# A change to a kernel

A Trainium2 kernel in raw Bass. Each change is traced through the code before it is run; then its result is given, and at the end why.

## The inputs

From the reference program:

~~~python
D_MODEL = 1024
BATCH = 1
SEQ = 256
DEPTH = 2
CHUNK = 64
N_A = DEPTH // 2
N_B = DEPTH - N_A
N_DENSE = (DEPTH + 1) // 2
N_MOE = DEPTH // 2
GMLP_CHUNK = 128
A_FFN = 6 * D_MODEL
A_HALF = A_FFN // 2
A_GROUPS = 8
A_GROUP_DIM = A_HALF // A_GROUPS
B_HEAD_DIM = 64
B_HEADS = D_MODEL // B_HEAD_DIM
Q_BLOCK = 128
D_FF = ((8 * D_MODEL // 3 + 255) // 256) * 256
N_EXPERTS = 8
TOP_K = 2
D_EXPERT = 7 * D_MODEL // 2
RMS_EPS = 1e-6
NEG_INF = -1e30
HEAD_DIM = 64
ROT_DIM = HEAD_DIM // 4
ROPE_THETA = 500000.0
DIL_GROUPS = ((128, 1), (512, 4), (2048, 16))
HEADS_PER_DIL_GROUP = 2
N_HEADS_A = len(DIL_GROUPS) * HEADS_PER_DIL_GROUP
N_HEADS_B = 6
N_HEADS_M = 4
MOBA_BLOCK = 256
MOBA_TOPK = 3
MOBA_Q_CHUNK = 32
N_MEM = 256
D_FF_2 = 4 * D_MODEL
N_BRANCH = 3
WIDTH_A = N_HEADS_A * HEAD_DIM
WIDTH_A_OUT = HEADS_PER_DIL_GROUP * HEAD_DIM
WIDTH_B = N_HEADS_B * HEAD_DIM
WIDTH_M = N_HEADS_M * HEAD_DIM
D_IN = 3 * WIDTH_A + 3 * WIDTH_B + WIDTH_M + N_BRANCH * D_MODEL
def setup_inputs(seed=0):
    out = dict(first_inputs(seed))
    for name, value in second_inputs(seed + 1).items():
        if name != "x":
            out[name + "_2"] = value
    return out
def setup_inputs(seed=0):
    import zlib
    import numpy as np
    out = dict(_drawn_inputs(seed))
    spreads = {}
    factors = {'a_v_norm_g': 3.173,
     'kv_norm_g': 8.0,
     'kv_b_f': 3.658,
     'k_norm_g': 3.925,
     'b_norm_g': 4.478,
     'q_norm_g': 8.0,
     'norm_mix_2': 3.945,
     'norm_mem_2': 8.0}
    for name, (base, spread) in spreads.items():
        noise = np.random.default_rng([zlib.crc32(name.encode()), seed]).standard_normal(out[name].shape)
        drawn = base * np.exp(spread * noise) if base else spread * noise
        out[name] = jnp.asarray(drawn.astype(out[name].dtype))
    for name, factor in factors.items():
        out[name] = (out[name] * factor).astype(out[name].dtype)
    return out
~~~

## The kernel

This version passes the check below. Parts that the changes do not touch are left out, as marked.

~~~python
from contextlib import ExitStack
import concourse.bass as bass
from concourse import mybir
F32 = mybir.dt.float32
F32R = mybir.dt.float32r
BF16 = mybir.dt.bfloat16
I32 = mybir.dt.int32
U32 = mybir.dt.uint32
ALU = mybir.AluOpType
ACT = mybir.ActivationFunctionType
AX = mybir.AxisListType
P = 128
S = 256
NT = S // P
D = 1024
KC = D // P
BANK = 512
EPS = 1e-6
DEPTH = 2
HD = 64
# ... lines 21 to 26 left out
HEADS = D // HD
N_EXP = 8
D_EXP = 3584
NS = D_EXP // BANK
SLOTS = P
# ... lines 32 to 39 left out
ROT = 8
UNIT = 2048
# ... lines 42 to 44 left out
C_ID, C_TRI, C_IOTA, C_ONES, C_COS = 0, 128, 256, 384, 640
# ... lines 46 to 49 left out
G_M = 40
G_K, G_Q, G_BF, G_L = 48, 49, 50, 51
N_SML = G_L + DEPTH * 3 * KC
# ... lines 53 to 99 left out
T_NUM, T_BANK, T_PREV = {}, {}, {}
def number_fills():
    last = [None, None]
    for where, keys in (("first", T_FIRST), ("layer", T_LAYER)):
        if where == "layer":
            last = [None, None]
        for n, k in enumerate(keys):
            bank = k[-1] % 2
# ... lines 108 to 132 left out
    return keys + [("dn", N_STEP - 1, i) for i in range(2)]
EXPERT = expert_units()
N_EU = len(EXPERT)
# ... lines 136 to 141 stand in the diff
    for t in range(NT):
        n = 8 // (t + 1)
        for h0 in range(0, HEADS, n):
# ... lines 145 to 171 left out
N_I1, N_I2 = len(ITEMS1), len(ITEMS2)
def program(nc, x, mem, cst_d, masks_d, sml_d, gv_d, gfin_d, a_w_spatial, kv_f, m_w_router, w_first, w_expert,
            w_layer, out):
    ctx = ExitStack()
    with ctx:
        def sb(name, shape, dt=F32):
# ... lines 178 to 188 stand in the diff
        t_lo = sb("t_lo", [P, KC, S], F32R)
# ... lines 190 to 197 stand in the diff
        maskb = sb("maskb", [P, N_MASK, P], BF16)
        wf2 = sb("wf2", [P, KC, 2 * HEADS], F32R)
        wr2 = wf2[:, :, 0:2 * N_EXP]
        ss = sb("ss", [P, NT])
        var = sb("var", [P, 2 * HEADS])
# ... lines 203 to 210 left out
        ident = cst[:, C_ID:C_ID + P]
        tri = cst[:, C_TRI:C_TRI + P]
        iota = cst[:, C_IOTA:C_IOTA + P]
# ... lines 214 to 217 left out
        def slab(n, width=NT * D, at=0):
            return arena[:, n * NT * D + at:n * NT * D + at + width]
# ... lines 220 to 227 left out
        gate_t = slab(3).rearrange("p (t n) -> p t n", t=NT)
        sq_t = slab(4).rearrange("p (t n) -> p t n", t=NT)
        k_more = slab(5).rearrange("p (h n) -> p h n", h=KC)
        fz, fa, fe, ncum = [qz[:, i, :] for i in range(4)]
        wf = kT[:, 0, 0:KC * HEADS].rearrange("p (k n) -> p k n", k=KC)
# ... lines 233 to 242 stand in the diff
        mif = slab(1, NT * 8, at=D + 48).rearrange("p (t n) -> p t n", t=NT)
        gw = slab(1, NT * 4, at=D + 64).rearrange("p (t n) -> p t n", t=NT)
        one1 = slab(1, NT * 8, at=D + 80).rearrange("p (t n) -> p t n", t=NT)
        chosen = slab(1, NT * 8, at=D + 96).rearrange("p (t n) -> p t n", t=NT)
        gate1 = slab(1, NT * 8, at=D + 112).rearrange("p (t n) -> p t n", t=NT)
        gate2 = slab(1, NT * 8, at=D + 128).rearrange("p (t n) -> p t n", t=NT)
        gates = slab(1, NT * 16, at=D + 144).rearrange("p (t n) -> p t n", t=NT)
        place = slab(1, NT * 16, at=D + 176).rearrange("p (t n) -> p t n", t=NT)
# ... lines 251 to 257 left out
        Y = ctx.enter_context(nc.psum_tensor("Y", [P, 4, BANK], F32))
        U = ctx.enter_context(nc.psum_tensor("U", [P, 2, BANK], F32))
        T = ctx.enter_context(nc.psum_tensor("T", [P, 2, BANK], F32))
# ... lines 261 to 263 left out
        pT_sb = pr[:, :, :].rearrange("p a n -> p (a n)")
        def pair(n):
            return [U[:, t, :] for t in range(NT)] if n % 2 == 0 else [Y[:, t, :] for t in range(NT)]
# ... lines 267 to 274 stand in the diff
            return ("in", NQ + GATES[b // 2]), b % 2
        s_const = sem("s_const")
# ... lines 277 to 282 left out
        s_mask = sem("s_mask")
        s_wsp = sem("s_wsp")
# ... lines 285 to 291 stand in the diff
        s_bf = sem("s_bf")
        loaded = [sem(f"loaded{i}") for i in range(RING)]
# ... lines 294 to 310 left out
        h_done = sem("h_done")
# ... lines 312 to 319 left out
        l_filled = sem("l_filled")
# ... lines 321 to 341 left out
        e_loaded = [sem(f"e_loaded{i}") for i in range(E_RAW)]
        e_hi = sem("e_hi")
# ... lines 344 to 350 stand in the diff
        e_turn = sem("e_turn")
        e_comb = sem("e_comb")
        e_silu = sem("e_silu")
        e_hid = sem("e_hid")
# ... lines 355 to 360 stand in the diff
        e_pass = sem("e_pass")
        s_out = sem("s_out")
# ... lines 363 to 387 left out
        def h_no(stage, t, l=None):
            n = H_STAGE[stage] * NT + t + 1
            return n if l is None else l * (2 * NT) + n
# ... lines 391 to 406 left out
        def late(key, t):
            return rsn[:, LATE[key], t:t + 1]
# ... lines 409 to 411 left out
        def item_no(i, l=None):
            return i + 1 if l is None else l * N_I2 + N_I1 + i + 1
# ... lines 414 to 425 left out
        def _(sp):
            sp.dma_start(ident, cst_d[:, C_ID:C_ID + P]).then_inc(s_const, 16)
            sp.dma_start(sml[:, :], sml_d).then_inc(s_const, 16)
            sp.dma_start(h[:, 0, :], x[0, 0:P, :]).then_inc(s_x[0], 16)
            half = slice(0, UNIT // 2)
            sp.dma_start(raw[:, 0, half], w_first[0, :, half]).then_inc(s_half, 16)
            half = slice(UNIT // 2, UNIT)
            sp.dma_start(raw[:, 0, half], w_first[0, :, half]).then_inc(loaded[0], 16)
            for u in range(1, N_FIRST):
                if u == 1:
                    sp.dma_start(h[:, 1, :], x[0, P:S, :]).then_inc(s_x[1], 16)
# ... lines 437 to 441 left out
            npass = sp.alloc_register("npass")
# ... lines 443 to 451 left out
            passes = sp.value_load(npass_i[0:1, 0:1], min_val=1, max_val=2)
            units = sp.snap(passes * N_EU + E_RAW)
            sp.wait_ge(e_lo, units)
            for l in range(DEPTH):
                for u in range(N_FIRST, N_FIRST + N_LAYER):
                    if u == N_FIRST + RING:
                        sp.wait_ge(h_done, h_no("X", 1, l))
# ... lines 459 to 461 left out
            for t in range(NT):
                sp.wait_ge(xr_ready, xr_no("O") + DEPTH * 2 + t + 1)
                sp.dma_start(out[0, t * P:(t + 1) * P, :], xr[:, t, :]).then_inc(s_out, 16)
            sp.wait_ge(s_out, NT * 16)
        @block.gpsimd
        def _(pool):
# ... lines 468 to 472 left out
            pool.dma_start(wf, kv_f.rearrange("(kc p) n -> p kc n", p=P)).then_inc(s_wf, 16)
            pool.dma_start(wr, m_w_router[0].rearrange("(kc p) n -> p kc n", p=P)).then_inc(s_wr, 16)
            pool.memset(qz[HD:HD + 1, :, :], 1.0).then_inc(s_zero, 1)
# ... lines 476 to 482 stand in the diff
        @block.scalar
        def _(act):
            at = [0]
            def hi(u, l=None):
# ... lines 487 to 492 left out
                act.activation(w_hi[:, s, :], raw[:, s, :], ACT.Copy).then_inc(hi_ready, 1)
# ... lines 494 to 503 left out
            def split_rows(name, dest, gain, l=None, groups=4, start=0):
                for g in range(start, groups):
                    act.wait_ge(t_filled, filled((name, g), l))
                    b = T_BANK[name, g]
                    t, k0, tok = token_tile(g)
                    if gain is None:
                        last = act.activation(dest[:, k0:k0 + 4, tok], T[:, b, :].rearrange("p (k n) -> p k n", k=4), ACT.Copy)
                    else:
                        for i in range(4):
                            last = act.activation(dest[:, k0 + i, tok], T[:, b, i * P:(i + 1) * P], ACT.Copy,
                                                  scale=gain[:, k0 + i:k0 + i + 1])
# ... lines 515 to 591 left out
            for n, (landed, signal) in enumerate(((s_half, half_hi), (loaded[0], hi_ready))):
                half = slice(n * UNIT // 2, (n + 1) * UNIT // 2)
                act.wait_ge(landed, 16)
                act.activation(w_hi[:, 0, half], raw[:, 0, half], ACT.Copy).then_inc(signal, 1)
# ... lines 596 to 603 left out
            def spatial():
                for j in range(1, NT * A_GROUPS, 2):
                    t, g = j // A_GROUPS, j % A_GROUPS
                    act.wait_ge(t_filled, filled(("sp", j)))
                    act.activation(v_a[:, t, g * A_GD:(g + 1) * A_GD], T[:, T_BANK["sp", j], 0:A_GD], ACT.Identity,
                                   bias=sml[:, G_BT + g:G_BT + g + 1]).then_inc(sp_a, 1)
# ... lines 610 to 616 left out
            def evac_part(key, banks):
                name, c = key
                dest = {"kv": (k_t, v_t), "bi": (q_t, gate_t)}[name][c // 2]
# ... lines 620 to 627 left out
            act.activation(fe[0:HEADS, :], fa[0:HEADS, :], ACT.Exp).then_inc(f_e, 1)
            ahead(("bi", 0, 0))
            act.wait_ge(f_z, 2)
            act.activation(fe[0:HEADS, :], fa[0:HEADS, :], ACT.Ln).then_inc(f_e, 1)
            root("K", 2 * HEADS)
            evac_part(QKVG[2], pair(2))
            def odd_heads(name, dest, g, gain):
                act.wait_ge(t_filled, filled((name, g)))
                act.activation(dest(g, 1), turned_heads(name, g, 1), ACT.Copy, scale=gain[HD:P, :]).then_inc(odd_done, 1)
# ... lines 637 to 652 left out
            def beside1(i):
                if i in (-1, 2):
                    evac_part(*{-1: (QKVG[5], pair(0)), 2: (QKVG[6], side)}[i])
                if i == 4:
                    act.wait_ge(bi_tile0, 1)
                    act.activation(gate_t[:, 0, BANK:2 * BANK], side[0], ACT.Sigmoid,
                                   scale=late("KV", 0)).then_inc(gate_tile0, 1)
                if AHEAD1[i + 1]:
                    ahead(AHEAD1[i + 1])
            softmax(ITEMS1, beside1)
            ahead(("bi", 3, 1))
# ... lines 664 to 698 stand in the diff
                k = 0
                def e_hi_next():
                    nonlocal k
                    s = unit_slot(k)
                    act.wait_ge(e_loaded[k % E_RAW], ld + (k // E_RAW + 1) * 16)
                    act.wait_ge(e_used, base + (k + 1))
                    act.activation(w_hi[:, s, :], e_raw(k), ACT.Copy).then_inc(e_hi, 1)
                    k += 1
# ... lines 707 to 718 stand in the diff
                        e_ahead(EU["up", g, 0])
                        act.wait_ge(e_used, base + (EU["dn", g - 2, 1] + 1 + RING))
                        output()
                    e_ahead(EU["up", g, 3])
                    act.wait_ge(e_used, base + (EU["up", g, 3] + 1 + RING))
                    if g >= 1:
                        act.wait_ge(e_hid, step0 + g)
                    act.activation(gu[:, 0, :], U[:, 0, :], ACT.Silu).then_inc(e_silu, 1)
                    if g >= 1:
                        e_ahead(EU["dn", g - 1, 1])
# ... lines 729 to 736 stand in the diff
            passes = act.value_load(npass_i[0:1, 0:1], min_val=1, max_val=2)
            act.wait_ge(e_used, passes * N_EU + RING)
            output()
            for l in range(DEPTH):
# ... lines 741 to 774 left out
                act.activation(t_hi[:, 0:4, P:S], T[:, 0, :].rearrange("p (k n) -> p k n", k=4), ACT.Copy).then_inc(t_split, 1)
                act.wait_ge(t_filled, filled(("oT2", 3), l))
                act.activation(t_hi[:, 4:6, P:S], T[:, 1, 0:S].rearrange("p (k n) -> p k n", k=2), ACT.Copy).then_inc(t_split, 1)
# ... lines 778 to 786 left out
            for t in range(NT):
                act.wait_ge(n_var, norm_no("X") + DEPTH * 3 + t)
                act.activation(sd[:, t:t + 1], var[:, t:t + 1], ACT.Sqrt).then_inc(n_sd, 1)
        @block.vector
        def _(dve):
# ... lines 792 to 797 left out
            def lo(u, l=None):
                s = unit_slot(u)
                dve.wait_ge(hi_ready, u + 1 if l is None else l * N_LAYER + (u + 1))
                dve.tensor_tensor(w_lo[:, s, :], raw[:, s, :], w_hi[:, s, :].bitcast(F32), ALU.subtract).then_inc(lo_ready, 1)
# ... lines 802 to 830 left out
            def split_rows(name, hi_d, lo_d, gain, l=None, groups=4, start=0):
                for g in range(start, groups):
                    dve.wait_ge(t_split, split((name, g), l))
                    b = T_BANK[name, g]
                    t, k0, tok = token_tile(g)
# ... lines 836 to 897 left out
            def add_tile(t):
                for n in range(2):
                    hs = h[:, t, n * BANK:(n + 1) * BANK]
                    last = dve.tensor_tensor(hs, hs, Y[:, 2 * t + n, :], ALU.add)
                return last
# ... lines 903 to 931 left out
            for n, (rounded, signal) in enumerate(((half_hi, half_lo), (hi_ready, lo_ready))):
                half = slice(n * UNIT // 2, (n + 1) * UNIT // 2)
# ... lines 934 to 1022 left out
            dve.tensor_tensor(fz[0:HEADS, :], T[0:HEADS, 0, 0:S], fe[0:HEADS, :], ALU.mult).then_inc(t_done, 1)
# ... lines 1024 to 1026 left out
            dve.tensor_tensor(fa[0:HEADS, :], fe[0:HEADS, :], fz[0:HEADS, :], ALU.min).then_inc(f_z, 1)
            dve.wait_ge(s_wr, 16)
            order(dve.tensor_copy(wr2[:, :, 0:N_EXP], wr))
            dve.tensor_tensor(wr2[:, :, N_EXP:2 * N_EXP], wr, wr2[:, :, 0:N_EXP].bitcast(F32),
                              ALU.subtract).then_inc(r_wr, 1)
            dve.wait_ge(f_e, 1)
            dve.tensor_scalar(fa[0:HEADS, :], fe[0:HEADS, :], 1.0, None, ALU.add).then_inc(f_z, 1)
# ... lines 1034 to 1037 left out
            dve.tensor_tensor_scan(ncum[0:HEADS, :], ones2[0:HEADS, :], fa[0:HEADS, :], 0.0, ALU.mult, ALU.subtract).then_inc(ncum_ready, 1)
            def even_heads(name, dest, g, gain):
                dve.wait_ge(t_filled, filled((name, g)))
                dve.tensor_scalar(dest(g, 0), turned_heads(name, g, 0), gain[0:HD, :], None, ALU.mult).then_inc(t_done, 1)
# ... lines 1042 to 1058 left out
            def output_gate(t):
                dve.tensor_tensor(xr[:, t, :], xr[:, t, :], gate_t[:, t, :], ALU.mult).then_inc(xr_ready, 1)
            def finish1(t):
                over_sums(t, HEADS).then_inc(o_done, 1)
# ... lines 1063 to 1078 left out
            add_tile(0).then_inc(h_done, 1)
            split_rows("nM", x_hi, x_lo, gains(G_M), groups=2)
            dve.wait_ge(unit_used, used(("bo", 3)))
            add_tile(1).then_inc(h_done, 1)
            ahead(("bo", 3))
            after_h("B")
# ... lines 1085 to 1091 stand in the diff
            order(dve.tensor_tensor(lg, U[:, :, 0:N_EXP], lg, ALU.add))
            for t in range(NT):
                last = dve.max(mx8[:, t, :], lg[:, t, :])
# ... lines 1095 to 1102 left out
            for t in range(NT):
                last = dve.scalar_tensor_tensor(chosen[:, t, :], iota8, mif[:, t, 1:2], one1[:, t, :], ALU.is_equal, ALU.add)
            last.then_inc(r_chosen, 1)
            for t in range(NT):
# ... lines 1107 to 1121 stand in the diff
            order(dve.tensor_scalar(most[:, 1:2], most[:, 0:1], SLOTS + 0.5, 1.0, ALU.is_gt, ALU.add))
            dve.tensor_copy(npass_i[:, :], most[:, 1:2]).then_inc(r_done, 1)
            order(dve.scalar_tensor_tensor(place[:, :, 0:N_EXP], U[:, :, 16:16 + N_EXP], 1.0, chosen, ALU.add, ALU.mult))
            order(dve.tensor_scalar(place[:, :, 0:N_EXP], place[:, :, 0:N_EXP], -1.0, None, ALU.add))
# ... lines 1126 to 1129 left out
            order(dve.tensor_tensor(gw[:, :, 3:4], gw[:, :, 1:2], gw[:, :, 2:3], ALU.mult))
            for t in range(NT):
                dve.tensor_scalar(gate1[:, t, :], iota8, mif[:, t, 0:1], gw[:, t, 2:3], ALU.is_equal, ALU.mult)
# ... lines 1133 to 1159 stand in the diff
                    nonlocal k
                    s = unit_slot(k)
                    dve.wait_ge(e_hi, base + (k + 1))
                    dve.tensor_tensor(w_lo[:, s, :], e_raw(k), w_hi[:, s, :].bitcast(F32), ALU.subtract).then_inc(e_lo, 1)
                    k += 1
# ... lines 1165 to 1176 stand in the diff
                    if g >= 1:
                        e_ahead(EU["dn", g - 1, 1])
                    dve.wait_ge(e_thi, step0 + (g + 1))
                    sl = slice(4 * (g % 2), 4 * (g % 2) + 4)
                    dve.tensor_tensor(t_lo[:, sl, 0:SLOTS], T[:, g % 2, :].rearrange("p (k n) -> p k n", k=4),
# ... lines 1182 to 1202 stand in the diff
                    while at[0] < u:
                        lo(at[0], l)
                        at[0] += 1
                lo_until(N_FIRST + AHEAD - 1)
# ... lines 1207 to 1218 stand in the diff
                ahead(("in", 0, 0), l)
                row_scale(h, "X", l)
                ahead(("in", 1, 1), l)
                split_rows("nMem", t_hi, t_lo, layer_gain(l, 1), l, groups=2)
# ... lines 1223 to 1228 left out
                for t in range(NT):
# ... lines 1230 to 1232 left out
                    shape = [P, 2, 12, ROT]
# ... lines 1234 to 1265 left out
                for g, n in ((2, 4), (3, 2)):
                    dve.wait_ge(t_split, split(("oT2", g), l))
                    k = slice(4 * (g - 2), 4 * (g - 2) + n)
                    dve.tensor_tensor(t_lo[:, k, P:S], T[:, g % 2, 0:n * P].rearrange("p (k n) -> p k n", k=n),
                                      t_hi[:, k, P:S].bitcast(F32), ALU.subtract).then_inc(t_done, 1)
# ... lines 1271 to 1284 left out
                def all_branches(t):
                    branch_sums(1, t)
                    dve.wait_ge(branch, pj_no(1, t, l))
                    dve.tensor_tensor(xr[:, t, :], xr[:, t, :], gat[:, t, D:2 * D], ALU.add).then_inc(xr_ready, 1)
# ... lines 1289 to 1323 left out
        def _(pe):
            def products(acc, a_hi, a_lo, b_hi, b_lo, first, last):
                pe.matmul(acc, a_hi, b_hi, start=first, stop=False)
                pe.matmul(acc, a_lo, b_hi, start=False, stop=False)
                return pe.matmul(acc, a_hi, b_lo, start=False, stop=last)
# ... lines 1329 to 1352 left out
            def up_tile(key, hf, t, banks, a_hi, a_lo, in_halves=False):
                s = unit_slot(UNITS[(*key, hf)])
                for q in range(4):
                    if in_halves and q == 2:
                        pe.wait_ge(lo_ready, 1)
                    kc = 4 * hf + q
                    w = slice(q * BANK, (q + 1) * BANK)
                    tok = slice(t * P, (t + 1) * P)
# ... lines 1361 to 1363 left out
            def up(key, banks, a_hi, a_lo, l=None):
# ... lines 1365 to 1380 left out
            def down_tile(key, t, a_hi, a_lo, first, final):
                s = unit_slot(UNITS[key])
                tok = slice(t * P, (t + 1) * P)
# ... lines 1384 to 1426 left out
            def turn_rows(name, rows, l=None, groups=4, start=0):
                for g in range(start, groups):
                    bank = fill((name, g), l)
# ... lines 1430 to 1434 left out
            def turn_hidden(key, chunks, l=None):
                pe.wait_ge(hid_ready, hid(key, l))
                for b in range(chunks // 2):
                    k = (*key, b) if chunks == 4 else key
                    bank = fill(k, l)
# ... lines 1440 to 1448 left out
            def mlp(name, dname, n_chunks, chunks, per, between, l=None, moved=None):
# ... lines 1450 to 1456 left out
                for c in range(n_chunks):
                    banks = hid_banks((name, c))
# ... lines 1459 to 1479 left out
            def spatial():
                for j in range(NT * A_GROUPS):
                    t, g = j // A_GROUPS, j % A_GROUPS
                    pe.wait_ge(v_ready, t + 1)
                    if j < 2:
                        bank = fill(("sp", j))
                    else:
                        pe.wait_ge((sp_v, sp_a)[j % 2], j // 2)
                        bank = T[:, T_BANK["sp", j], :]
# ... lines 1489 to 1548 left out
            for c in range(NA):
# ... lines 1550 to 1553 left out
                if c == 2:
                    pe.wait_ge(s_wsp, 16)
                    for i in range(2):
                        bank = fill(("wsT", i))
# ... lines 1558 to 1563 left out
            def forget_rows():
                pe.wait_ge(f_wf, 1)
                bank = fill(("fT", 0))
# ... lines 1567 to 1576 left out
            def turn_heads(name, rows, groups):
                for g in groups:
# ... lines 1579 to 1581 left out
                    bank = fill((name, g))
# ... lines 1583 to 1615 left out
            up_tile(("kv", 3), 1, 1, pair(0), x_hi, x_lo).then_inc(unit_used, 1)
# ... lines 1617 to 1632 left out
                    h_tile("B")(1)
# ... lines 1634 to 1641 left out
            pe.matmul(U[:, 0, 16:16 + N_EXP], tri, chosen[:, 0, :], start=True, stop=True)
            pe.matmul(U[:, 1, 16:16 + N_EXP], ones, chosen[:, 0, :], start=True, stop=False)
# ... lines 1644 to 1678 stand in the diff
                        pe.wait_ge(e_lo, base + (k + 1 + E_RAW))
# ... lines 1680 to 1692 stand in the diff
                        r = unit_slot(k)
                        pe.wait_ge(e_lo, base + (k + 1 + E_RAW))
# ... lines 1695 to 1701 left out
                for g in range(N_STEP):
# ... lines 1703 to 1706 left out
                    if s == 1:
                        pe.wait_ge(e_comb, n0 + (e + 1))
                    if s in (1, 2):
                        for j in (2 * s - 2, 2 * s - 1):
                            if s == 2:
                                pe.wait_ge(e_add, scat0 + (e * E_SCAT + j - 1))
# ... lines 1713 to 1726 stand in the diff
                    last.then_inc(e_tf, 1)
                    if g >= 1:
                        e_down(g - 1, (1,))
                e_down(N_STEP - 1, (0, 1))
                pe.wait_ge(r_done, 1)
                pe.reg_load(npass, npass_i[0:1, 0:1])
# ... lines 1733 to 1739 stand in the diff
                if l == 0:
                    turn_first("nX", h, h_tile("X", l), l)
# ... lines 1742 to 1751 left out
                def gates(b):
# ... lines 1753 to 1766 left out
                for name, cols in (("qT2", q_at), ("kT2", k_at)):
                    for g in range(4):
                        bank = fill((name, g), l)
# ... lines 1770 to 1783 left out
                for g, n in ((2, 4), (3, 2)):
                    bank = fill(("oT2", g), l)
# ... lines 1786 to 1790 left out
                y_rows = lambda t, l=l: pe.wait_ge(xr_ready, xr_no(("Y0", "Y")[t], l))
                def branch_part(kc, t):
# ... lines 1793 to 1795 left out
                    tok = slice(t * P, (t + 1) * P)
# ... lines 1797 to 1841 left out
def laid_out(np, a):
# ... lines 1843 to 1856 left out
    for e in range(N_EXP):
        up = cols(a["m_w_in"][0, e]).reshape(2, NS, 2, P, UNIT)
# ... lines 1859 to 1870 left out
def kernel(**inputs):
# ... lines 1872 to 1876 left out
    sml = np.zeros((P, N_SML), f32)
    for at, name in ((G_A, "a_norm_g"), (G_F, "f_norm_g"), (G_KV, "kv_norm_g"), (G_B, "b_norm_g"), (G_M, "m_norm_g")):
        sml[:, at:at + KC] = a[name].reshape(KC, P).T
    sml[:, G_BT:G_BT + A_GROUPS] = a["a_b_spatial"][0].T
    sml[:, G_K] = np.tile(a["k_norm_g"], 2)
    sml[:, G_Q] = np.tile(a["q_norm_g"][0], 2)
# ... lines 1883 to 1901 left out
~~~

## The check

Each version is built for the chip and then run in the instruction-level simulator with its race detector on. The run must end, and the outputs must be finite and agree with the reference within bounds. A version can fail by a data race, a semaphore race, a deadlock, NaN or inf, wrong values, a read of memory that it has not written, or a refusal by the build. The simulator fills memory that was never written with NaN and refuses most reads of bytes that still belong to an earlier tile.

## Change 1, to the kernel above

~~~diff
--- before.py
+++ after.py
@@ -136,6 +136,7 @@
 EU = {k: n for n, k in enumerate(EXPERT)}
 assert N_EU % RING == 0 and N_EU % E_RAW == 0
 E_SCAT = 4
+FILLS = [(), (), (), (0,), (1,), (2, 3), ()]
 CAUSAL, NEAR, D4, D4OFF, D16, D16OFF = range(N_MASK)
 def items_first():
     out = []
@@ -178,11 +179,15 @@
             return ctx.enter_context(nc.sbuf_tensor(name, shape, dt))
         def sem(name):
             return ctx.enter_context(nc.semaphore(name))
+        def two_views(name, shape):
+            offset = (nc.sbuf_base + 31) // 32 * 32
+            rounded = sb(name + "_r", shape, F32R)
+            return nc.alloc_sbuf_tensor_at(name, shape, F32, offset=offset), rounded
         raw = sb("raw", [P, RING, UNIT])
         w_hi = sb("w_hi", [P, RING, UNIT], F32R)
         w_lo = sb("w_lo", [P, RING, UNIT], F32R)
         h = sb("h", [P, NT, D])
-        xr = sb("xr", [P, NT, D])
+        xr, xr_hi = two_views("xr", [P, NT, D])
         x_hi = sb("x_hi", [P, KC, S], F32R)
         x_lo = sb("x_lo", [P, KC, S], F32R)
         t_hi = sb("t_hi", [P, KC, S], F32R)
@@ -190,8 +195,8 @@
         gu = sb("gu", [P, NT, BANK])
         pr = sb("pr", [P, NT, BANK])
         arena = sb("arena", [P, 6 * NT * D])
-        qz = sb("qz", [P, HEADS, S])
-        kT = sb("kT", [P, KC, S])
+        qz, qzr = two_views("qz", [P, HEADS, S])
+        kT, kTr = two_views("kT", [P, KC, S])
         cst = sb("cst", [P, N_CST])
         sml = sb("sml", [P, N_SML])
         identb = sb("identb", [P, P], BF16)
@@ -233,10 +238,11 @@
         wr = kT[:, 1, 0:KC * N_EXP].rearrange("p (k n) -> p k n", k=KC)
         gq = slab(3, 1)
         diag = pr[:, :, 0:P]
-        disp = slab(0, NT * SLOTS, at=D).rearrange("p (t n) -> p t n", t=NT)
-        dispg = slab(0, NT * SLOTS, at=D + 256).rearrange("p (t n) -> p t n", t=NT)
-        comb = slab(0, S, at=D + 512)
-        ye = slab(1, D)
+        xr_lo = kTr[:, :, :].rearrange("p k n -> p (k n)").rearrange("p (t d) -> p t d", t=NT)
+        disp = [qzr[:, NT * i:NT * i + NT, :] for i in range(2)]
+        comb = qzr[:, 4, :]
+        ye_hi = qzr[:, 5:9, :].rearrange("p k n -> p (k n)")
+        ye_lo = qzr[:, 9:13, :].rearrange("p k n -> p (k n)")
         lg = slab(1, NT * 8, at=D).rearrange("p (t n) -> p t n", t=NT)
         mx8 = slab(1, NT * 8, at=D + 16).rearrange("p (t n) -> p t n", t=NT)
         mi8 = slab(1, NT * 8, at=D + 32).bitcast(U32).rearrange("p (t n) -> p t n", t=NT)
@@ -267,8 +273,21 @@
         side = [Y[:, NT + t, :] for t in range(NT)]
         def branch_banks(br):
             return {0: [Y[:, 0, :], Y[:, 1, :]], 2: [U[:, 0, :], U[:, 1, :]], 1: [Y[:, 2, :], Y[:, 3, :]]}[br]
-        def tokens(e):
-            return slice(e % 2 * SLOTS, (e % 2 + 1) * SLOTS)
+        def gathered(e):
+            slot = e % 3
+            if slot == 2:
+                return t_hi[:, :, SLOTS:2 * SLOTS], t_lo[:, :, SLOTS:2 * SLOTS]
+            tok = slice(slot * SLOTS, (slot + 1) * SLOTS)
+            return x_hi[:, :, tok], x_lo[:, :, tok]
+        def gather_bank(m, f):
+            return Y[:, 3 - (f if m == 0 else f % 2), :]
+        def turned_gather(m, f, i, half):
+            c = i * 2 * SLOTS + half * SLOTS
+            return gather_bank(m, f)[:, c:c + SLOTS]
+        def gathered_no(m, f, half):
+            return half * 4 + f + 1 if m == 0 else 8 * m + 2 * f + half + 1
+        def expert_tokens_no(e):
+            return 4 * (e + 1) if e < 2 else 8 * (e // 2) + 8
         def hid_banks(key):
             return pair(1 if key[1] == 1 else 0)
         def gate_unit(b):
@@ -285,7 +304,8 @@
         s_gv = sem("s_gv")
         s_wf = sem("s_wf")
         s_wr = sem("s_wr")
-        xr_copied = sem("xr_copied")
+        xr_rounded = sem("xr_rounded")
+        xr_split = sem("xr_split")
         s_mem = sem("s_mem")
         s_gfin = sem("s_gfin")
         s_zero = sem("s_zero")
@@ -344,7 +364,6 @@
         e_lo = sem("e_lo")
         e_used = sem("e_used")
         e_disp = sem("e_disp")
-        e_gates = sem("e_gates")
         e_gath = sem("e_gath")
         e_ghi = sem("e_ghi")
         e_glo = sem("e_glo")
@@ -355,6 +374,7 @@
         e_tf = sem("e_tf")
         e_thi = sem("e_thi")
         e_tlo = sem("e_tlo")
+        e_yhi = sem("e_yhi")
         e_y = sem("e_y")
         e_scat = sem("e_scat")
         e_add = sem("e_add")
@@ -476,7 +496,7 @@
             pool.wait_ge(ncum_ready, 1)
             pool.dma_start(kT[HD:HD + 1, :, :], ncum[0:KC, :]).then_inc(s_ncum, 16)
             pool.dma_start(k_more[HD:HD + 1, :, :], ncum[KC:HEADS, :]).then_inc(s_ncum, 16)
-            pool.wait_ge(l_filled, item_no(N_I1 - 1))
+            pool.wait_ge(h_done, h_no("X", 1, 0))
             pool.memset(qz[:, :, :], 0.0).then_inc(s_zero, 1)
             pool.wait_ge(o_done, o_no(1, DEPTH - 1))
             pool.dma_start(gfin, gfin_d.partition_broadcast(P)).then_inc(s_gfin, 16)
@@ -664,35 +684,34 @@
             act.wait_ge(unit_used, used(("bi", 3, 1)))
             act.activation(gate_t[:, 1, BANK:2 * BANK], side[1], ACT.Sigmoid, scale=late("KV", 1)).then_inc(proj_out, 1)
             split_rows("oT", x_hi, None, start=2)
-            def keep_rows(t):
-                act.wait_ge(h_done, h_no("B", t))
-                act.activation(xr[:, t, :], h[:, t, :], ACT.Copy).then_inc(xr_copied, 1)
             ahead(("bo", 2))
             split_rows("nM", x_hi, gains(G_M), groups=2)
             ahead(("bo", 3))
-            keep_rows(0)
             split_rows("nM", x_hi, gains(G_M), start=2)
             root("M", NT)
-            keep_rows(1)
+            for t in range(NT):
+                act.activation(xr_hi[:, t, :], h[:, t, :], ACT.Copy, scale=late("M", t)).then_inc(xr_rounded, 1)
             act.wait_ge(r_diff, 1)
             act.activation(gw[:, :, 1:2], gw[:, :, 0:1], ACT.Exp).then_inc(r_exp, 1)
             act.activation(sd[:, 0:1], gw[:, 0, 0:1], ACT.Silu)
             act.wait_ge(unit_used, N_FIRST)
             act.sem_inc(e_used, RING)
-            def gather_hi(e, b, n):
+            def gather_hi(m, f, half, n):
                 act.wait_ge(e_gath, n)
-                for i in range(4):
-                    k = 4 * b + i
-                    last = act.activation(x_hi[:, k, tokens(e)], Y[:, 3 - b, i * SLOTS:(i + 1) * SLOTS], ACT.Copy,
+                dest = gathered(2 * m + half)[0]
+                for i in range(2):
+                    k = 2 * f + i
+                    last = act.activation(dest[:, k, :], turned_gather(m, f, i, half), ACT.Copy,
                                           scale=sml[:, G_M + k:G_M + k + 1])
                 last.then_inc(e_ghi, 1)
             def output():
                 for n in range(2):
-                    last = act.activation(ye[:, n * BANK:(n + 1) * BANK], Y[:, n, :], ACT.Copy)
-                last.then_inc(e_y, 1)
+                    last = act.activation(ye_hi[:, n * BANK:(n + 1) * BANK], Y[:, n, :], ACT.Copy)
+                last.then_inc(e_yhi, 1)
             npass = act.alloc_register("npass")
             with act.Fori(0, npass) as ps:
                 gath0 = act.snap(ps * (2 * N_EXP))
+                glo0 = act.snap(ps * (4 * N_EXP))
                 base = act.snap(ps * N_EU)
                 ld = act.snap(ps * (N_EU // E_RAW * 16))
                 step0 = act.snap(ps * N_STEP)
@@ -707,12 +726,15 @@
                 def e_ahead(n):
                     while k < min(n + AHEAD + 1, N_EU):
                         e_hi_next()
-                e_hi_next()
-                for b in range(2):
-                    gather_hi(0, b, gath0 + (b + 1))
-                e_ahead(-1)
                 act.wait_ge(e_used, base + RING)
                 output()
+                e_hi_next()
+                for f in range(4):
+                    gather_hi(0, f, 0, gath0 + (f + 1))
+                e_ahead(-1)
+                for f in range(4):
+                    act.wait_ge(e_glo, glo0 + gathered_no(0, f, 0))
+                    gather_hi(0, f, 1, gath0 + (f + 1))
                 for g in range(N_STEP):
                     e, s = g // NS, g % NS
                     if s == 1 and e >= 1:
@@ -729,8 +751,10 @@
                     act.wait_ge(e_tf, step0 + (g + 1))
                     act.activation(t_hi[:, 4 * (g % 2):4 * (g % 2) + 4, 0:SLOTS],
                                    T[:, g % 2, :].rearrange("p (k n) -> p k n", k=4), ACT.Copy).then_inc(e_thi, 1)
-                    if s in (4, 5) and e + 1 < N_EXP:
-                        gather_hi(e + 1, s - 4, gath0 + (2 * (e + 1) + s - 3))
+                    for f in FILLS[s] if e % 2 == 1 and e + 1 < N_EXP else ():
+                        m = (e + 1) // 2
+                        for half in range(2):
+                            gather_hi(m, f, half, gath0 + (4 * m + f + 1))
                 e_ahead(N_EU)
                 act.wait_ge(r_done, 1)
                 act.reg_load(npass, npass_i[0:1, 0:1])
@@ -1085,7 +1109,7 @@
             square_sums(h, lambda t: (gu, pr)[t][:, :, :].rearrange("p t n -> p (t n)"))
             split_rows("nM", x_hi, x_lo, gains(G_M), start=2)
             row_factors("M")
-            dve.memset(comb, 0.0).then_inc(e_comb, 1)
+            dve.memset(comb.bitcast(F32), 0.0).then_inc(e_comb, 1)
             dve.wait_ge(rs_ready, rs_no("M"))
             dve.wait_ge(r_logits, 1)
             order(dve.tensor_copy(lg, U[:, :, N_EXP:2 * N_EXP]))
@@ -1107,15 +1131,17 @@
                 last = dve.scalar_tensor_tensor(gw[:, t, 0:1], mx8[:, t, 1:2], mx8[:, t, 0:1], late("M", t),
                                                 ALU.subtract, ALU.mult)
             last.then_inc(r_diff, 1)
-            def dispatch(e):
+            def dispatch(m):
                 for t in range(NT):
-                    last = dve.tensor_scalar(disp[:, t, :], iota, place[:, t, e:e + 1], late("M", t), ALU.is_equal, ALU.mult)
+                    for half in range(2):
+                        e = 2 * m + half
+                        last = dve.tensor_scalar(disp[m % 2][:, t, half * SLOTS:(half + 1) * SLOTS], iota,
+                                                 place[:, t, e:e + 1], None, ALU.is_equal)
                 last.then_inc(e_disp, 1)
-            def dispatch_gates(e):
-                for t in range(NT):
-                    last = dve.tensor_scalar(dispg[:, t, :], iota, place[:, t, e:e + 1], gates[:, t, e:e + 1],
-                                             ALU.is_equal, ALU.mult)
-                last.then_inc(e_gates, 1)
+            for t in range(NT):
+                dve.wait_ge(xr_rounded, t + 1)
+                dve.scalar_tensor_tensor(xr_lo[:, t, :], h[:, t, :], late("M", t), xr_hi[:, t, :].bitcast(F32),
+                                         ALU.mult, ALU.subtract).then_inc(xr_split, 1)
             dve.wait_ge(r_chosen, 1)
             dve.wait_ge(r_place, 1)
             order(dve.tensor_reduce(most[:, 0:1], U[:, 0, 32:32 + N_EXP], AX.X, ALU.max))
@@ -1133,27 +1159,35 @@
                 last = dve.tensor_scalar(gate2[:, t, :], iota8, mif[:, t, 1:2], gw[:, t, 3:4], ALU.is_equal, ALU.mult)
             order(last)
             order(dve.tensor_tensor(gates[:, :, 0:N_EXP], gate1, gate2, ALU.add))
-            dispatch_gates(0)
             dve.wait_ge(r_done, 1)
             npass = dve.value_load(npass_i[0:1, 0:1], min_val=1, max_val=2)
-            def gather_lo(e, b, n):
+            def gather_lo(m, f, half, n):
                 dve.wait_ge(e_ghi, n)
-                for i in range(4):
-                    k = 4 * b + i
-                    last = dve.scalar_tensor_tensor(x_lo[:, k, tokens(e)], Y[:, 3 - b, i * SLOTS:(i + 1) * SLOTS],
-                                                    sml[:, G_M + k:G_M + k + 1], x_hi[:, k, tokens(e)].bitcast(F32),
+                rounded, dest = gathered(2 * m + half)
+                for i in range(2):
+                    k = 2 * f + i
+                    last = dve.scalar_tensor_tensor(dest[:, k, :], turned_gather(m, f, i, half),
+                                                    sml[:, G_M + k:G_M + k + 1], rounded[:, k, :].bitcast(F32),
                                                     ALU.mult, ALU.subtract)
                 last.then_inc(e_glo, 1)
-            def put_back(j, n, banks):
+            def output_lo(n):
+                dve.wait_ge(e_yhi, n)
+                for b in range(2):
+                    c = slice(b * BANK, (b + 1) * BANK)
+                    last = dve.tensor_tensor(ye_lo[:, c], Y[:, b, :], ye_hi[:, c].bitcast(F32), ALU.subtract)
+                last.then_inc(e_y, 1)
+            def add_gated(e, j, bank):
+                hs = h[:, j // 2, j % 2 * BANK:(j % 2 + 1) * BANK]
+                return dve.scalar_tensor_tensor(hs, bank, gates[:, j // 2, e:e + 1], hs, ALU.mult, ALU.add)
+            def put_back(e, j, n, banks):
                 dve.wait_ge(e_scat, n)
-                hs = h[:, j // 2, j % 2 * BANK:(j % 2 + 1) * BANK]
-                dve.tensor_tensor(hs, hs, banks[j], ALU.add).then_inc(e_add, 1)
+                add_gated(e, j, banks[j]).then_inc(e_add, 1)
             in_loop = [Y[:, 2, :], Y[:, 3, :], Y[:, 2, :], Y[:, 3, :]]
             with dve.Fori(0, npass) as ps:
                 n0 = dve.snap(ps * N_EXP)
                 base = dve.snap(ps * N_EU)
                 step0 = dve.snap(ps * N_STEP)
-                gath0 = dve.snap(ps * (2 * N_EXP))
+                gath0 = dve.snap(ps * (4 * N_EXP))
                 scat0 = dve.snap(ps * (N_EXP * E_SCAT))
                 k = 0
                 def e_lo_next():
@@ -1165,12 +1199,20 @@
                 def e_ahead(n):
                     while k < min(n + AHEAD + 1, N_EU):
                         e_lo_next()
+                output_lo(n0 + 1)
                 e_lo_next()
-                for b in range(2):
-                    gather_lo(0, b, gath0 + (b + 1))
+                for f in range(4):
+                    gather_lo(0, f, 0, gath0 + gathered_no(0, f, 0))
                 e_ahead(-1)
+                for f in range(4):
+                    gather_lo(0, f, 1, gath0 + gathered_no(0, f, 1))
                 for g in range(N_STEP):
                     e, s = g // NS, g % NS
+                    if s == 1 and e >= 1:
+                        e_ahead(EU["up", g, 0])
+                        output_lo(n0 + (e + 1))
+                    if s == 0 and e % 2 == 1 and e + 1 < N_EXP:
+                        dispatch((e + 1) // 2)
                     e_ahead(EU["up", g, 3])
                     dve.wait_ge(e_silu, step0 + (g + 1))
                     dve.tensor_tensor(pr[:, 0, :], gu[:, 0, :], U[:, 1, :], ALU.mult).then_inc(e_hid, 1)
@@ -1182,21 +1224,20 @@
                                       t_hi[:, sl, 0:SLOTS].bitcast(F32), ALU.subtract).then_inc(e_tlo, 1)
                     if s in (1, 2):
                         for j in (2 * s - 2, 2 * s - 1):
-                            put_back(j, scat0 + (e * E_SCAT + j + 1), in_loop)
+                            put_back((e - 1) % N_EXP, j, scat0 + (e * E_SCAT + j + 1), in_loop)
                     if s == 3:
                         dve.wait_ge(e_turn, n0 + (e + 1))
                         dve.tensor_copy(comb, Y[:, 2, 0:S]).then_inc(e_comb, 1)
-                        if e + 1 < N_EXP:
-                            dispatch(e + 1)
-                            dispatch_gates(e + 1)
-                    if s in (4, 5) and e + 1 < N_EXP:
-                        gather_lo(e + 1, s - 4, gath0 + (2 * (e + 1) + s - 3))
+                    for f in FILLS[s] if e % 2 == 1 and e + 1 < N_EXP else ():
+                        m = (e + 1) // 2
+                        for half in range(2):
+                            gather_lo(m, f, half, gath0 + gathered_no(m, f, 1))
                 e_ahead(N_EU)
                 order_pass = dve.tensor_scalar(place[:, :, 0:N_EXP], place[:, :, 0:N_EXP], -float(SLOTS), None, ALU.add)
                 order_pass.then_inc(e_pass, 1)
                 dve.wait_ge(e_pass, ps + 1)
                 dispatch(0)
-                dispatch_gates(0)
+            output_lo(npass * N_EXP + 1)
             for l in range(DEPTH):
                 at[0] = max(at[0], N_FIRST) if l == 0 else at[0] - N_LAYER
                 def lo_until(u):
@@ -1207,12 +1248,17 @@
                 if l == 0:
                     dve.wait_ge(e_scat, npass * (N_EXP * E_SCAT) + E_SCAT // 2)
                 dve.wait_ge(y_tile, l * 2 + sums_no("bo"))
-                add_tile(0).then_inc(h_done, 1)
+                def add_last(t):
+                    if l > 0:
+                        return add_tile(t)
+                    add_gated(N_EXP - 1, 2 * t, Y[:, 2 * t, :])
+                    return add_gated(N_EXP - 1, 2 * t + 1, Y[:, 2 * t + 1, :])
+                add_last(0).then_inc(h_done, 1)
                 split_rows("nX", x_hi, x_lo, layer_gain(l, 0), l, groups=2)
                 if l == 0:
                     dve.wait_ge(e_scat, npass * (N_EXP * E_SCAT) + E_SCAT)
                 dve.wait_ge(unit_used, l * N_LAYER + N_FIRST)
-                add_tile(1).then_inc(h_done, 1)
+                add_last(1).then_inc(h_done, 1)
                 lo_until(N_FIRST + AHEAD)
                 split_rows("nX", x_hi, x_lo, layer_gain(l, 0), l, start=2)
                 after_h("X", l)
@@ -1644,35 +1690,39 @@
             pe.matmul(U[:, 1, 16:16 + N_EXP], tri, chosen[:, 1, :], start=False, stop=True)
             pe.matmul(U[:, 0, 32:32 + N_EXP], ones, chosen[:, 0, :], start=True, stop=False)
             pe.matmul(U[:, 0, 32:32 + N_EXP], ones, chosen[:, 1, :], start=False, stop=True).then_inc(r_place, 1)
-            pe.wait_ge(xr_copied, NT)
-            def gather(b, disp_no):
-                pe.wait_ge(e_disp, disp_no)
-                for q in range(4):
-                    kc = 4 * b + q
+            pe.wait_ge(xr_split, NT)
+            def gather(m, f):
+                for i in range(2):
+                    bank = gather_bank(m, f)[:, i * 2 * SLOTS:(i + 1) * 2 * SLOTS]
+                    c = slice((2 * f + i) * P, (2 * f + i + 1) * P)
                     for t in range(NT):
-                        last = pe.matmul(Y[:, 3 - b, q * SLOTS:(q + 1) * SLOTS], xr[:, t, kc * P:(kc + 1) * P], disp[:, t, :],
-                                         start=t == 0, stop=t == NT - 1)
+                        pe.matmul(bank, xr_hi[:, t, c], disp[m % 2][:, t, :], start=t == 0, stop=False)
+                        last = pe.matmul(bank, xr_lo[:, t, c], disp[m % 2][:, t, :], start=False, stop=t == NT - 1)
                 last.then_inc(e_gath, 1)
             def put_back(j, bank):
                 t, n = j // 2, j % 2
-                pe.matmul(bank, comb[:, t * P:(t + 1) * P], ye[:, n * BANK:(n + 1) * BANK],
-                          start=True, stop=True).then_inc(e_scat, 1)
+                c = slice(n * BANK, (n + 1) * BANK)
+                pe.matmul(bank, comb[:, t * P:(t + 1) * P], ye_hi[:, c], start=True, stop=False)
+                pe.matmul(bank, comb[:, t * P:(t + 1) * P], ye_lo[:, c], start=False, stop=True).then_inc(e_scat, 1)
             npass = pe.alloc_register("npass")
             with pe.Fori(0, npass) as ps:
-                disp0 = pe.snap(ps * N_EXP)
+                disp0 = pe.snap(ps * (N_EXP // 2))
                 n0 = pe.snap(ps * N_EXP)
                 base = pe.snap(ps * N_EU)
                 step0 = pe.snap(ps * N_STEP)
-                gath0 = pe.snap(ps * (2 * N_EXP))
+                gath0 = pe.snap(ps * (4 * N_EXP))
                 scat0 = pe.snap(ps * (N_EXP * E_SCAT))
-                for b in range(2):
-                    gather(b, disp0 + 1)
+                pe.wait_ge(e_disp, disp0 + 1)
+                for f in range(4):
+                    if f == 2:
+                        pe.wait_ge(e_y, n0 + 1)
+                    gather(0, f)
                 def e_up(g):
                     if g >= 1:
                         pe.wait_ge(e_hid, step0 + g)
                     if g % NS == 0:
-                        pe.wait_ge(e_glo, gath0 + (2 * (g // NS) + 2))
-                    tok = tokens(g // NS)
+                        pe.wait_ge(e_glo, gath0 + expert_tokens_no(g // NS))
+                    g_hi, g_lo = gathered(g // NS)
                     for j in range(4):
                         k = EU["up", g, j]
                         r = unit_slot(k)
@@ -1680,13 +1730,15 @@
                         for q in range(4):
                             kc = 4 * (j % 2) + q
                             w = slice(q * BANK, (q + 1) * BANK)
-                            last = products(U[:, j // 2, :], x_hi[:, kc, tok], x_lo[:, kc, tok], w_hi[:, r, w], w_lo[:, r, w],
+                            last = products(U[:, j // 2, :], g_hi[:, kc, :], g_lo[:, kc, :], w_hi[:, r, w], w_lo[:, r, w],
                                             kc == 0, kc == KC - 1)
                         last.then_inc(e_used, 1)
                 def e_down(g, units):
                     e, s = g // NS, g % NS
                     if s == 0 and 0 in units:
                         pe.wait_ge(e_y, n0 + (e + 1))
+                        if e == 0:
+                            pe.wait_ge(e_glo, gath0 + expert_tokens_no(1))
                     pe.wait_ge(e_tlo, step0 + (g + 1))
                     for i in units:
                         k = EU["dn", g, i]
@@ -1713,14 +1765,19 @@
                             put_back(j, Y[:, 2 + j % 2, :])
                     if s == 3:
                         pe.wait_ge(e_add, scat0 + (e * E_SCAT + 4))
-                        pe.wait_ge(e_gates, n0 + (e + 1))
                         for t in range(NT):
-                            last = pe.transpose(Y[:, 2, t * P:(t + 1) * P], dispg[:, t, :], ident)
+                            c = slice(e % 2 * SLOTS, (e % 2 + 1) * SLOTS)
+                            last = pe.transpose(Y[:, 2, t * P:(t + 1) * P], disp[e // 2 % 2][:, t, c].bitcast(F32), ident)
                         last.then_inc(e_turn, 1)
-                    if s in (4, 5) and e + 1 < N_EXP:
-                        if s == 5:
+                    for f in FILLS[s] if e % 2 == 1 and e + 1 < N_EXP else ():
+                        m = (e + 1) // 2
+                        if f == 0:
+                            pe.wait_ge(e_disp, disp0 + (m + 1))
+                        elif f == 1:
                             pe.wait_ge(e_comb, n0 + (e + 2))
-                        gather(s - 4, disp0 + (e + 2))
+                        else:
+                            pe.wait_ge(e_glo, gath0 + gathered_no(m, f - 2, 1))
+                        gather(m, f)
                     pe.wait_ge(e_hid, step0 + (g + 1))
                     for q in range(4):
                         last = pe.transpose(T[:, g % 2, q * P:(q + 1) * P], pr[:, 0, q * P:(q + 1) * P], ident)
@@ -1733,7 +1790,7 @@
             passes = pe.value_load(npass_i[0:1, 0:1], min_val=1, max_val=2)
             pe.wait_ge(e_y, passes * N_EXP + 1)
             pe.wait_ge(e_comb, passes * N_EXP + 1)
-            pe.wait_ge(e_glo, passes * (2 * N_EXP))
+            pe.wait_ge(e_glo, passes * (4 * N_EXP))
             for j in range(E_SCAT):
                 put_back(j, Y[:, j, :])
             for l in range(DEPTH):
~~~

### Trace

1. The hunks, in order.
- `FILLS` sets which gather parts run at which step. `two_views` puts F32 and F32R names on the same bytes for `xr`, `qz` and `kT`.
- `xr_lo` lies in `kT`. `disp`, `comb`, `ye_hi` and `ye_lo` lie in `qz`. The arena copies and `dispg` go.
- `gathered(e)` is a three-slot ring: `x_hi` halves 0 and 1, then columns 128:256 of `t_hi`/`t_lo`. Helpers for banks and counts are added.
- Semaphores: `xr_copied` and `e_gates` go; `xr_rounded`, `xr_split` and `e_yhi` come.
- Pool: the zeroing of `qz` now waits on `h_done`.
- Scalar: `keep_rows` goes; `xr_hi` is h times `late("M", t)`; gathers run per pair; `output` moves ahead of the first weights.
- Vector: `xr_lo`, paired `dispatch`, `output_lo`, `add_gated`, `add_last`.
- Tensor: gathers and put-backs as hi plus lo F32R products, with new waits.

2. Views and space. `xr_lo` needs 2·1024 = 2048 elements per partition and `kT` has 8·256 = 2048. In `qz`, `disp` takes rows 0-3, `comb` row 4, `ye_hi` rows 5-8 and `ye_lo` rows 9-12, out of 16. The second name is placed at a given offset, so nothing grows. F32R operands are paired with F32R operands, and the transpose uses `disp` bitcast to F32 with `ident`. The zero fill of `comb` goes through `bitcast(F32)`. The Trainium skill does not say that this is refused.

3. Is `qz` zeroed while still in use? The Pool wait is `h_no("X", 1, 0)`, raised by `add_last(1)`. That comes after `dve.wait_ge(e_scat, npass * (N_EXP * E_SCAT) + E_SCAT)`, so the last reads of `comb` and `ye` are complete. The first writes into `qz` and `kT` follow the "bo" products, which follow the attention reads. This is closed on the printed lines; the consumers of `s_zero` are left out.

4. `e_disp`. There is one dispatch before the loop (its call is in omitted lines), then m = 1, 2, 3 at s == 0 of e = 1, 3, 5, then `dispatch(0)`: four per pass. This matches `disp0 = ps * (N_EXP // 2)` and the wait `disp0 + (m + 1)`. `dispatch(2)` at e = 3 overwrites `disp[0]`, last turned at e = 1, s = 3, where Vector waited on `e_turn`. The counts hold.

5. `e_gath`, `e_ghi`, `e_glo`. Tensor raises `e_gath` four times per pair, 16 per pass, equal to `2 * N_EXP`. The other two rise 8 per pair, 32 per pass.
- m = 0: half 0 gives 1..4 and half 1 gives 5..8. Expert 0 waits for 4 and expert 1 for 8.
- m = 1: f = 0 gives 9, 10 and f = 3 gives 15, 16. Experts 2 and 3 wait for 16.
- m = 3: the last value is 32, equal to the final wait `passes * (4 * N_EXP)`.

6. PSUM banks. For m = 0 the parts use Y3, Y2, Y1, Y0. Could f = 2 overwrite Y1 before it is emptied? `pe.wait_ge(e_y, n0 + 1)` stops it, and `e_y` now follows Vector's read. The first down product into Y0 waits for `e_glo` at 8.
For m ≥ 1, f = 0 in Y3 follows the wait on `e_add`, f = 1 in Y2 waits on `e_comb`, and f = 2, 3 wait on `gathered_no(m, f - 2, 1)`. Could Scalar and Vector read one bank together? For m = 0, half 1 on Scalar waits for Vector's half 0 of that f. For m ≥ 1 Vector waits for `gathered_no(m, f, 1)`, when both Scalar halves are done. No collision is found.

7. The token ring. At e = 1, experts 2 and 3 go to slots 2 and 0 while expert 1 reads slot 1. At e = 3, experts 4 and 5 go to slots 1 and 2 while 3 reads slot 0. At e = 5, 6 and 7 go to slots 0 and 1 while 5 reads slot 2. Hidden rows use only columns 0:128 of `t_hi`. No live slot is overwritten.

8. `e_y`, and a possible deadlock at loop entry. Scalar's `output()` waits for `e_used` at `base + RING`; in pass 0 `sem_inc` supplies RING. Vector's `output_lo(n0 + 1)` comes next, so Tensor passes f = 2. Later outputs at e = 1..7 give 8 per pass, and the one after the loop gives `passes * N_EXP + 1`. At s == 1 both engines run `e_ahead(EU["up", g, 0])` first, so `e_hi` meets its waiter. No cycle appears.

9. Arithmetic. The put-back at expert e adds expert e − 1, hence `(e - 1) % N_EXP`. In pass 0 at e = 0, `comb` is zero; in pass 1 it holds expert 7. `add_last` uses gate 7. The gates are per token and multiply token partitions, so the sums agree.

10. The first `xr_hi` writes:
`root("M", NT)`, then `act.activation(xr_hi[:, t, :], h[:, t, :], ACT.Copy, scale=late("M", t))`.
Two inputs are to be ordered. The removed `keep_rows` carried `act.wait_ge(h_done, h_no("B", t))`. `h` itself is probably covered, since the norm's square sums come after both `add_tile` calls.
`late("M", t)` is `rsn[:, LATE[key], t:t + 1]`, a new read on Scalar. Who writes it? Vector runs `row_factors("M")` and, before its own first use, `dve.wait_ge(rs_ready, rs_no("M"))`. Scalar's part of a norm, where printed, is `wait_ge(n_var, ...)` and then a Sqrt into `sd` with `then_inc(n_sd, 1)`. The factor therefore appears to be finished on Vector after Scalar's root has signalled.

11. Does a line order that read? Between `root` and the activation there is no wait on `rs_ready`. The next Scalar wait, `r_diff`, comes after both activations. In the other direction, `dve.wait_ge(xr_rounded, t + 1)` orders only the result. The engines run unsynchronized except for semaphores, as the Trainium skill's architecture page states, so Scalar can read `rsn` while Vector still has to write it. The body of `root` is left out. Only a wait on the finished factors inside it would close this, and its printed sibling has none.

12. Later `xr_lo` is ordered by `xr_rounded`, and Tensor waits for `xr_split` at NT. The gates stay in the arena until `add_last(1)`; the layer writers of that slab are in omitted lines.

13. Weighing. The loop counts, banks and ring close. The open place is Scalar's read of `late("M", t)`, a column that Vector writes after Scalar's square root, with no printed wait between. It is met before the expert loop. The forecast is a data race on `rsn`, short of certainty because `root` is not printed.

Verdict before the run: it fails with a data race (chance of passing: 36 in 100).

### Result

The version passed the check. It also gave the right result on a Trainium2 chip.

## Why change 1 passed

A near version failed with a data race:

~~~text
PsumBankConflict: PSUM bank conflict (core 0): Activation READ(Y) and the earlier DVE READ(Y) both use PSUM bank 3, partitions 0-31, and nothing orders them: the earlier instruction is DVE instruction #425 and engine Activation is only synchronized with DVE instructions through #422.
[cut]
~~~

From that version to this one:

~~~diff
--- before.py
+++ after.py
@@ -712,4 +712,5 @@
             with act.Fori(0, npass) as ps:
                 gath0 = act.snap(ps * (2 * N_EXP))
+                glo0 = act.snap(ps * (4 * N_EXP))
                 base = act.snap(ps * N_EU)
                 ld = act.snap(ps * (N_EU // E_RAW * 16))
@@ -733,4 +734,5 @@
                 e_ahead(-1)
                 for f in range(4):
+                    act.wait_ge(e_glo, glo0 + gathered_no(0, f, 0))
                     gather_hi(0, f, 1, gath0 + (f + 1))
                 for g in range(N_STEP):
@@ -1230,5 +1232,5 @@
                         m = (e + 1) // 2
                         for half in range(2):
-                            gather_lo(m, f, half, gath0 + gathered_no(m, f, half))
+                            gather_lo(m, f, half, gath0 + gathered_no(m, f, 1))
                 e_ahead(N_EU)
                 order_pass = dve.tensor_scalar(place[:, :, 0:N_EXP], place[:, :, 0:N_EXP], -float(SLOTS), None, ALU.add)
~~~

The easiest place to break was the emptying of a gather bank by two engines. Each bank holds both experts of a pair: `turned_gather(m, f, i, half)` picks columns of one `gather_bank(m, f)`. Scalar reads them in `gather_hi`, Vector in `gather_lo`. The rule comes from the PSUM page and the message alike: two engines may not touch one bank and quadrant unordered, even to read.

For m = 0, Scalar's second half now waits `act.wait_ge(e_glo, glo0 + gathered_no(0, f, 0))`, so Vector has finished half 0 of part f. Vector's half 1 waits for `e_ghi` at `gathered_no(0, f, 1)`, that is 5 to 8. For m ≥ 1, Vector waits `gathered_no(m, f, 1)` for both halves, so Scalar has left the bank. Part f = 2, which reuses f = 0's bank, starts only after `e_glo` shows it emptied.

The near version lacked the m = 0 wait and used `half` instead of 1. There Scalar could read half 1 while Vector read half 0. The message reports such an Activation and DVE read pair on `Y`, bank 3, likely Y[:, 3, :], which holds f = 0 at m = 0 and f = 0 and 2 later. It does not say which; both places are ordered now. The chip run was also right.

The trace in hindsight. Steps 11 and 13 went wrong, on an inference made in step 10. Step 10 infers that `rsn` "appears to be finished on Vector after Scalar's root has signalled"; step 11 concludes that "Scalar can read `rsn` while Vector still has to write it" unless `root` holds a wait, and step 13 makes this the forecast. The printed lines show neither the writer of `rsn` nor the waits in `root("M", NT)`. They show `dve.wait_ge(rs_ready, rs_no("M"))`, so a completion count for the factors exists, but the final `n_var`/`n_sd` loop was taken as a model for `root` without evidence. That was an open question, not a visible missing order. The pass shows no detected race there; which line orders it is not printed.

Step 6 had already asked the decisive question and closed it with the right two waits; step 13 should have named that as the riskiest access. Its counts recheck: `expert_tokens_no(1)` is 8, and for m = 1 the waits are 10, 12, 14, 16. Step 7 leaves out the wrap to the next pass; Scalar's wait at `base + RING` precedes the new `gather_hi` writes to the ring.

To carry over. A suspected missing wait in an unprinted helper is an open question and should not outrank what the printed waits close.
